# A change to a kernel

A Trainium2 kernel in raw Bass. Each change is traced through the code before it is run; then its result is given, and at the end why.

## The inputs

From the reference program:

~~~python
D_MODEL = 1024
BATCH = 1
SEQ = 512
DEPTH = 1
D_MIX = D_MODEL
D_REC = D_MIX // 2
D_ATT = D_MIX - D_REC
N_LRU_BLOCKS = 8
LRU_BLOCK = D_REC // N_LRU_BLOCKS
LRU_C = 8.0
CONV_WIDTH = 4
HEAD_DIM = 64
N_HEADS = D_ATT // HEAD_DIM
DILATED_PATTERNS = ((128, 1), (512, 4), (2048, 16))
ROPE_THETA = 10000.0
NORM_EPS = 1e-6
NEG_INF = -1e30
D_IN_PROJ = 2 * D_REC + 4 * D_ATT
SPLIT_IDX = (D_REC, 2 * D_REC, 2 * D_REC + D_ATT, 2 * D_REC + 2 * D_ATT, 2 * D_REC + 3 * D_ATT)
GRID_W = 64
CTX_LEN = 256
N_BRANCH = 3
BRANCH_WIDTH = D_MODEL // 2
POOL_WINDOWS = (2, 4, 8, 16)
POOL_GROUPS = len(POOL_WINDOWS)
POOL_GROUP_DIM = BRANCH_WIDTH // POOL_GROUPS
DIFF_HEAD_DIM = 64
DIFF_HEADS = BRANCH_WIDTH // (2 * DIFF_HEAD_DIM)
DIFF_V_DIM = 2 * DIFF_HEAD_DIM
DIFF_QK_WIDTH = DIFF_HEADS * 2 * DIFF_HEAD_DIM
DIFF_V_WIDTH = DIFF_HEADS * DIFF_V_DIM
ROPE_AXIS_FREQS = DIFF_HEAD_DIM // 4
Q_BLOCK = 128
RWKV_HEAD = 64
RWKV_HEADS = BRANCH_WIDTH // RWKV_HEAD
DECAY_LORA = 64
def setup_inputs(seed=0):
    out = dict(first_inputs(seed))
    for name, value in second_inputs(seed + 1).items():
        if name != "x":
            out[name + "_2"] = value
    return out
def setup_inputs(seed=0):
    import zlib
    import numpy as np
    out = dict(_drawn_inputs(seed))
    spreads = {}
    factors = {'conv_b': 3.531,
     'b_rg_a': 8.0,
     'b_rg_x': 8.0,
     'norm1_g_2': 4.24,
     'norm2_g_2': 3.234,
     'pool_scale_2': 3.405,
     'q_norm_g_2': 8.0,
     'k_norm_g_2': 8.0,
     'lambda_qk_2': 4.548,
     'subln_g_2': 27.596,
     'decay_w2_2': 6.55,
     'aaa_a0_2': 2.711,
     'aaa_a2_2': 3.628,
     'k_k_2': 22.417,
     'k_a_2': 3.399,
     'gn_w_2': 43.028,
     'gn_b_2': 64.0}
    for name, (base, spread) in spreads.items():
        noise = np.random.default_rng([zlib.crc32(name.encode()), seed]).standard_normal(out[name].shape)
        drawn = base * np.exp(spread * noise) if base else spread * noise
        out[name] = jnp.asarray(drawn.astype(out[name].dtype))
    for name, factor in factors.items():
        out[name] = (out[name] * factor).astype(out[name].dtype)
    return out
~~~

## The kernel

This version passes the check below. Parts that the changes do not touch are left out, as marked.

~~~python
import math
from contextlib import ExitStack
import numpy as np
import concourse.bass as bass
from concourse import mybir
F = mybir.dt.float32
I32 = mybir.dt.int32
U32 = mybir.dt.uint32
ALU = mybir.AluOpType
ACT = mybir.ActivationFunctionType
AX = mybir.AxisListType.X
D = 1024
# ... lines 13 to 34 left out
NPARAM = _o
# ... lines 36 to 48 left out
CONSTS, NCONST = offsets(CONST_SPEC)
# ... lines 50 to 67 left out
class Line:
# ... lines 69 to 73 left out
    def wait_ge(self, *tokens):
        for sem, value in tokens:
            if value > self.seen.get(id(sem), 0):
                self.seen[id(sem)] = value
                self.e.wait_ge(sem, value)
# ... lines 79 to 86 left out
    def mark(self, *name):
        self.at[name] = self.n
# ... lines 89 to 115 left out
    def ts(self, out, a, s1, s2, op0, op1=None):
        self.begins()
        if s2 is None:
            return self.ends(self.e.tensor_scalar(out, a, s1, None, op0))
        return self.ends(self.e.tensor_scalar(out, a, s1, s2, op0, op1))
# ... lines 121 to 138 left out
    def turn(self, out, a):
        self.begins()
        return self.ends(self.e.transpose(out, a))
    def scan(self, out, d0, d1):
        self.begins()
        return self.ends(self.e.tensor_tensor_scan(out, d0, d1, 0.0, ALU.mult, ALU.add))
    def max8(self, out, a):
        self.begins()
        return self.ends(self.e.max(out, a))
    def index8(self, out, m, a):
        self.begins()
        return self.ends(self.e.max_index(out, m, a))
    def act(self, out, a, func, **kw):
        self.begins()
        return self.ends(self.e.activation(out, a, func, **kw))
    def mm(self, out, lhs, rhs, start, stop):
        return self.ends(self.e.matmul(out, lhs, rhs, start=start, stop=stop))
    def tr(self, out, a, ident):
        return self.ends(self.e.transpose(out, a, ident))
class Psum:
    def __init__(self, tile):
        self.tile, self.place, self.freed = tile, {}, {}
        self.begin()
    def begin(self):
        self.who, self.turn = [None] * 8, {}
    def take(self, ring, *name):
        i = self.turn.get(ring, 0)
        self.turn[ring] = i + 1
        banks = ring[i % len(ring)]
        banks = banks if isinstance(banks, tuple) else (banks,)
        tokens = [t for b in banks if self.who[b] is not None for t in self.freed.get(self.who[b], ())]
        for b in banks:
            self.who[b] = name
        if len(banks) == 1:
            self.place[name] = self.tile[:, banks[0], :]
        else:
            self.place[name] = self.tile[:, banks[0]:banks[-1] + 1, :].rearrange("p a b -> p (a b)")
        return tokens
    def __getitem__(self, name):
        return self.place[name if isinstance(name, tuple) else (name,)]
    def free(self, token, *name):
        self.freed[name] = (token,)
class Late:
    def __init__(self):
        self.pend = []
    def step(self):
        self.pend = [g for g in self.pend if next(g, 0) != 0]
    def add(self, g):
        self.step()
        if next(g, 0) != 0:
            self.pend.append(g)
    def drain(self):
        while self.pend:
            self.step()
class Arena:
    def __init__(self, tile, n, top=0):
        self.t, self.n, self.top = tile, n, top
    def get(self, w, dt=None, **dims):
        a = self.t[:, self.top:self.top + w]
        self.top += w
        assert self.top <= self.n, (self.top, self.n)
        if dt is not None:
            a = a.bitcast(dt)
        if dims:
            names = " ".join(dims)
            a = a.rearrange(f"p ({names}) -> p {names}", **dims)
        return a
def bc(ap, n):
    return ap.unsqueeze(2).broadcast_to([128, ap.shape[1], n])
def bm(ap, n):
    return ap.unsqueeze(1).broadcast_to([128, n, ap.shape[1]])
ALL8 = (0, 1, 2, 3, 4, 5, 6, 7)
MBANK = (7,)
GBANK = (5,)
BRBANK = (0, 1, 3, 4, 5, 7)
LBANK = (0, 1, 2, 3, 4, 5, 6)
ABANK = (1, 2, 3, 4, 0)
OBANK = (5, 6)
YTBANK = (2,)
SPAIR = ((0, 1), (2, 3))
# ... lines 219 to 225 stand in the diff
        self.slot = {c: n % len(bufs) for n, c in enumerate(order)}
        self.before = {c: order[n - len(bufs)] for n, c in enumerate(order) if n >= len(bufs)}
    def buf(self, c):
        return self.bufs[self.slot[c]]
    def count(self, c):
        return self.counts[self.slot[c]]
    def landed(self, c):
        return self.count(c)["w", c]
MAIN_CHUNKS = [0, 1, 2, 3, 6, 7, 8, 9, 10, 11, 4, 5, *range(14, 24), 12, 13, 24, 25, *range(26, 34), *range(40, 45)]
FIRST_GATES = 3
TENSOR_STEPS = """
p1.00 p1.10 gate gate gate gate gate g1.00 gate g2.00 gate gate gate g1.10 gv.000 x1.00 a.000 kn0.00 g2.10 gate gate gv.100 u1.00 a.100 x1.10 kn0.10
kn1.00 u1.10 x2.00 gate p1.01 kn1.10 x2.10 gate p1.11 u2.00 gate x3.00 gate u3.00 gate x4.00 gate u2.10 u4.00 gate x5.00 gate x3.10 u5.00 gate gate
g1.01 s.000 u3.10 gate m.000 g2.01 gate gv.001 x4.10 a.001 x1.01 u4.10 kn0.01 s.001 u1.01 x5.10 kn1.01 gate u5.10 p1.02 g1.11 s.100 m.001 y.00 g2.11
x2.01 gate m.100 gv.010 x1.11 a.010 gv.101 kn0.11 a.101 u1.11 u2.01 kn1.11 gate x3.01 p1.12 u3.01 gate x4.01 gate x2.11 gate s.101 u4.01 u2.11 gate
m.101 x3.11 y.10 x5.01 gate gv.110 u5.01 a.110 u3.11 gate gate g1.02 s.010 x4.11 gate m.010 g2.02 gate gv.011 u4.11 a.011 x1.02 x5.11 kn0.02 s.011
gate u5.11 u1.02 kn1.02 g1.12 co.02 s.110 m.011 y.01 g2.12 m.110 x2.02 gate gv.111 gv.020 a.111 a.020 x1.12 kn0.12 s.111 p1.03 u1.12 m.111 y.11 gate
gv.120 u2.02 a.120 gate x3.02 gate u3.02 kn1.12 co.12 gate x2.12 x4.02 gate p1.13 u4.02 gate u2.12 x5.02 gate x3.12 u5.02 gate g1.03 s.020 u3.12 gate
m.020 gate g2.03 gate gate gv.021 x1.03 a.021 x4.12 kn0.03 u1.03 s.021 u4.12 kn1.03 co.03 x5.12 x2.03 gate u5.12 p1.04 g1.13 s.120 m.021 y.02 m.120
x1.13 gv.030 u2.03 a.030 u1.13 gv.121 gate a.121 x3.03 g2.13 gate s.121 gate m.121 y.12 kn0.13 gv.130 kn1.13 a.130 co.13 u3.03 x2.13 gate p1.14 x4.03
gate u2.13 u4.03 gate x3.13 x5.03 gate u3.13 u5.03 gate gate gate g1.04 s.030 x4.13 gate m.030 g2.04 gate u4.13 gv.031 x1.04 a.031 x5.13 kn0.04 gate
u5.13 s.031 u1.04 g1.14 s.130 kn1.04 co.04 gate m.130 x1.14 p1.05 gv.131 u1.14 a.131 m.031 y.03 g2.14 x2.04 gv.040 gate a.040 s.131 kn0.14 kn1.14
u2.04 gate co.14 m.131 x3.04 y.13 p1.15 u3.04 gv.140 gate a.140 x4.04 x2.14 gate u2.14 u4.04 gate x5.04 gate u5.04 gate gate x3.14 g1.05 u3.14 s.040
gate m.040 g2.05 gate x4.14 gv.041 gate u4.14 a.041 x1.05 x5.14 kn0.05 s.041 gate u5.14 u1.05 kn1.05 g1.15 s.140 co.05 x2.05 m.041 m.140 g2.15 y.04
gv.141 x1.15 a.141 kn0.15 gv.050 u1.15 s.141 a.050 kn1.15 gate co.15 x2.15 u2.05 m.141 x3.05 u2.15 y.14 x3.15 u3.05 gv.150 f.04 a.150 u3.15 x4.05 f.14
gate x4.15 gate gate gate gate gate u4.15 u4.05 f.04 x5.15 f.14 gate u5.15 x5.05 gate s.150 u5.05 gate s.050 m.150 gate gv.151 m.050 a.151 gate gv.051
s.151 a.051 gate s.051 m.151 y.15 end.1 m.051 gate y.05 end.0 gate gate gate
"""
VECTOR_STEPS = """
a.000 ls.00 a.100 p2.00 p3.00 ls.10 g1.00 p2.10 p3.10 g2.00 g1.10 x1.00 g2.10 u1.00 x1.10 u1.10 x2.00 x2.10 ls.01 u2.00 x3.00 p2.01 u3.00 p3.01 x4.00
ls.11 u4.00 u2.10 x5.00 p2.11 p3.11 x3.10 u5.00 g1.01 u3.10 m.000 g2.01 x4.10 x1.01 u4.10 u1.01 x5.10 u5.10 g1.11 m.001 g2.11 m.100 x1.11 x2.01 ls.02
u1.11 u2.01 x3.01 p2.02 u3.01 p3.02 x4.01 x2.11 ls.12 u4.01 u2.11 m.101 x5.01 x3.11 p2.12 p3.12 u5.01 u3.11 g1.02 m.010 x4.11 g2.02 u4.11 x5.11 x1.02
u5.11 u1.02 g1.12 m.110 m.011 g2.12 x2.02 co.02 x1.12 u1.12 m.111 ls.03 u2.02 p2.03 x3.02 p3.03 u3.02 x2.12 x4.02 co.12 u4.02 ls.13 x5.02 u2.12 x3.12
u5.02 p2.13 p3.13 g1.03 m.020 g2.03 u3.12 x1.03 x4.12 u1.03 u4.12 co.03 x5.12 x2.03 u5.12 g1.13 m.021 ls.04 x1.13 m.120 u1.13 u2.03 p2.04 p3.04 g2.13
m.121 x3.03 co.13 u3.03 x2.13 x4.03 ls.14 u2.13 u4.03 x3.13 x5.03 p2.14 p3.14 u5.03 u3.13 g1.04 x4.13 m.030 g2.04 u4.13 x5.13 x1.04 u5.13 u1.04 g1.14
co.04 m.130 x1.14 u1.14 ls.05 m.031 g2.14 x2.04 p2.05 p3.05 u2.04 co.14 m.131 x3.04 u3.04 ls.15 x4.04 x2.14 p2.15 u4.04 x5.04 p3.15 u5.04 u2.14 x3.14
g1.05 m.040 u3.14 g2.05 x4.14 u4.14 x5.14 x1.05 u5.14 u1.05 g1.15 m.140 x2.05 m.041 g2.15 y.04 x1.15 f.04 u1.15 f.04 co.05 co.15 x2.15 u2.05 m.141
x3.05 u2.15 f.04 y.14 x3.15 u3.05 f.14 x4.05 u3.15 f.14 x4.15 f.04 f.14 f.14 f.04 f.14 u4.15 x5.15 u4.05 u5.15 x5.05 u5.05 m.150 m.050 y.15 m.151
end.1 y.05 m.051 end.0
"""
SCALAR_STEPS = """
w.00 p1.00 gate p2.00 w.10 p1.10 gate p2.10 gate a.000 kn.00 kn.10 w.01 gate p1.01 p2.01 w.11 p1.11 gate a.100 p2.11 gate s.000 a.001 kn.01 s.001 w.02
p1.02 s.100 gate a.010 kn.11 p2.02 w.12 p1.12 a.101 gate s.101 p2.12 a.110 gate s.010 a.011 kn.02 s.011 s.110 gate a.111 a.020 s.111 w.03 p1.03 p2.03
kn.12 a.120 gate w.13 p1.13 p2.13 gate s.020 gate a.021 kn.03 s.021 w.04 p1.04 s.120 y.02 p2.04 a.121 a.030 s.121 gate y.12 kn.13 a.130 w.14 p1.14
p2.14 gate s.030 gate a.031 kn.04 s.130 s.031 w.05 p1.05 p2.05 a.131 gate a.040 s.131 kn.14 y.03 y.13 w.15 p1.15 p2.15 a.140 gate s.040 gate a.041
kn.05 s.041 s.140 a.141 kn.15 s.141 a.050 gate f.04 a.150 f.14 gate f.04 f.14 gate s.150 s.050 a.151 s.151 end.1 a.051 gate s.051 end.0 gate
"""
def steps(text):
    for s in text.split():
        name, at = (s.split(".") + [""])[:2]
        yield (name, *map(int, at), *[0] * (3 - len(at)))
def build(nc, T_):
    def internal(name, shape, dt=F):
        return nc.dram_tensor(name, shape, dt, kind="Internal").ap()
    mods1 = internal("mods1", (3072,))
    mods2 = internal("mods2", (2, 6144))
    xd = internal("xd", (128, 4096))
    kd = [internal(f"kd{i}", (128, w)) for i, w in enumerate((2048, 3072, 3072))]
    gd = internal("gd", (24, 128, 512))
    brd = internal("brd", (2, 128, 2048))
    fd = internal("fd", (S, D))
    out_rows = T_["out"].rearrange("o s d -> (o s) d")
    out_d = T_["out"].rearrange("o (t p) d -> p (o t) d", p=128)
    x_in = T_["x"].rearrange("o (t p) d -> p (o t) d", p=128)
    ctx_in = T_["ctx_2"].rearrange("o (t p) d -> p (o t) d", p=128)
    fdv = fd.rearrange("(t p) d -> p t d", p=128)
    ctx = ExitStack()
    with ctx:
        A_ = ctx.enter_context(nc.sbuf_tensor("arena", [128, NCOL], F))
        PSUM = ctx.enter_context(nc.psum_tensor("psum", [128, 8, 512], F))
        def sem(n):
            return ctx.enter_context(nc.semaphore(n))
        T, V, A, G, Y = Line(sem("s_pe"), False), Line(sem("s_dve"), True), Line(sem("s_act"), True), \
            Line(sem("s_pool"), True), Line(sem("s_sp"), False)
        ps = Psum(PSUM)
        counts = []
        def dma(name):
            counts.append(Count(sem("d_" + name)))
            return counts[-1]
        d_par, d_cst, d_x, d_bias, d_lnc, d_pos, d_wbd, d_na = [
            dma(n) for n in ("par", "cst", "x", "bias", "lnc", "pos", "wbd", "na")]
        d_mod = [dma(f"mod{i}") for i in range(3)]
        d_g1, d_n1, d_n3, d_tb, d_xd, d_br, d_rw, d_gn = [
            dma(n) for n in ("g1", "n1", "n3", "tb", "xd", "br", "rw", "gn")]
# ... lines 310 to 322 left out
        cst, par, eps = ar.get(NCONST), ar.get(NPARAM), ar.get(4)
# ... lines 324 to 340 left out
        VN, GB = [ar.get(2048, t=4, s=512) for _ in range(2)]
# ... lines 342 to 367 left out
        tmd = [ar.get(512) for _ in range(4)]
        B1, st2 = ar.get(2048, m=4, s=512), ar.get(64)
# ... lines 370 to 373 left out
        ATN = [tmd[0], tmd[1]]
# ... lines 375 to 426 left out
        c4 = lambda n: slice(128 * n, 128 * n + 128)
# ... lines 428 to 542 left out
        def pre_scalar():
# ... lines 544 to 552 left out
            for i in range(4):
                A.act(sq1, X[:, i, :], ACT.Square, accum_out=small1[:, i:i + 1])
            A.wait_ge(V["eps"])
            A.act(small1[:, 12:16], small1[:, 0:4], ACT.Sqrt, bias=eps[:, 0:1], scale=1.0 / D).then_inc("sq1")
# ... lines 557 to 569 left out
        def pre_vector():
# ... lines 571 to 575 left out
            V.zero(eps[:, 0:1], value=EPS)
            V.zero(eps[:, 1:2], value=GN_EPS)
            V.zero(eps[:, 2:3], value=0.0).then_inc("eps")
# ... lines 579 to 630 left out
        def proj1_scalar():
            for t, (c, m) in enumerate(PROJ1):
                if t == 1:
# ... lines 634 to 637 left out
                    A.act(lw[2], lw[1], ACT.Exp).then_inc("lw2")
# ... lines 639 to 738 left out
        squares, norm = [GB[:, m, :] for m in range(4)], VN[:, 0, :]
        def lru_tensor(t):
# ... lines 741 to 745 left out
            if t == 9:
                T.wait_ge(*ps.take(ALL8, "rs"))
                for m in range(4):
                    T.wait_ge(A["rsq", m])
                    T.mm(ps["rs"], ones, squares[m], m == 0, m == 3)
                T.then_inc("rs")
        def lru_scalar(t):
            m = t - 1
            if 0 <= m < 4:
# ... lines 755 to 760 left out
                A.act(a_, r_, ACT.Exp, scale=lw[7][:, m:m + 1])
# ... lines 762 to 767 left out
            if t == 8:
                A.wait_ge(V["ya", 3])
                for m in range(4):
                    A.act(squares[m], XC[:, m, :], ACT.Square).then_inc("rsq", m)
            if t == 10:
                A.wait_ge(T["rs"])
                A.act(norm, ps["rs"], ACT.Sqrt, bias=eps[:, 0:1], scale=1.0 / 512).then_inc("rsr")
# ... lines 775 to 857 left out
        def att_scalar():
            for x in range(len(IT1) + 3):
                if x < len(IT1):
# ... lines 861 to 866 left out
                    A.act(Pb[x % 3][:, 0:n], Sb[x % 3][:, 0:n], ACT.Exp, bias=st1[:, 56 + x % 3:57 + x % 3],
                          accum_out=st1[:, a:a + 1]).then_inc("p1", x)
# ... lines 869 to 875 left out
                if x in (11, 19, 27, 34):
                    i = (x - 11) // 8 if x < 34 else 3
                    A.wait_ge(V["yg", i])
                    A.act(sqj, YB[i % 2], ACT.Square, accum_out=st1[:, 40 + i:41 + i])
                if x in (12, 20, 28, 34):
                    i = (x - 12) // 8 if x < 34 else 3
                    A.act(st1[:, 44 + i:45 + i], st1[:, 40 + i:41 + i], ACT.Sqrt, bias=eps[:, 0:1],
# ... lines 883 to 942 left out
        def out1_tensor():
            T.wait_ge(V["yan"])
            for i in range(4):
# ... lines 946 to 955 left out
                for n in TURNS.get(i, ()):
                    T.wait_ge(V["h2", n])
                    turn8("f2", n, ht2[NORMS.index(n) % 2], ALL8)
# ... lines 959 to 969 left out
        def out1_scalar():
            def rms(x, n):
                A.act(sq2, x, ACT.Square, accum_out=nst[:, n:n + 1])
                A.act(nst[:, 16 + n:17 + n], nst[:, n:n + 1], ACT.Sqrt, bias=eps[:, 0:1], scale=1.0 / D).then_inc("nst", n)
# ... lines 974 to 991 left out
        def out1_vector():
            def normed(x, n, g, b):
                h, k = ht2[NORMS.index(n) % 2], NORMS.index(n)
# ... lines 995 to 1031 left out
        raw_of = {"q": lambda m: tmd[2 * (m % 2)], "k": lambda m: tmd[2 * (m % 2)], "kc": lambda m: KD[:, m, 0:256]}
        sq_of = {"q": lambda m: tmd[2 * (m % 2) + 1], "k": lambda m: tmd[2 * (m % 2) + 1],
                 "kc": lambda m: tmd[2 * (m % 2)][:, 0:256]}
# ... lines 1035 to 1046 left out
        def proj2_tensor():
# ... lines 1048 to 1051 left out
            def normed(n, m):
                yield
                w = wide(n)
                T.wait_ge(A["sq", n, m], *ps.take(ALL8, "bs", n, m))
# ... lines 1056 to 1079 left out
            T.mark("end2")
        def proj2_scalar():
            def normed(n, m):
# ... lines 1083 to 1088 left out
                A.act(sq_of[n](m), ps["p2", n, m][:, 0:w], ACT.Square).then_inc("sq", n, m)
                yield
                A.wait_ge(T["bs", n, m])
                A.act(sq_of[n](m), ps["bs", n, m][:, 0:w], ACT.Sqrt, bias=eps[:, 0:1], scale=1.0 / 64).then_inc("rt", n, m)
                ps.free(A.last(), "bs", n, m)
            late = Late()
            A.wait_ge(*end1())
            for n, m in TILES2:
                if n == "pool":
                    A.wait_ge(T["p2", n, m], V["pz"])
                    A.act(PP[:, m, 8:520], ps["p2", n, m], ACT.Copy).then_inc("pool", m)
                    ps.free(A.last(), "p2", n, m)
                    late.step()
                    if m == 3:
                        A.wait_ge(V["lq"])
                        A.act(small[:, 42:44], small[:, 40:42], ACT.Exp).then_inc("lq")
                elif n == "v":
                    A.wait_ge(T["p2", n, m])
                    A.act(VD[:, m, :], ps["p2", n, m], ACT.Copy).then_inc("v2", m)
                    ps.free(A.last(), "p2", n, m)
                    late.step()
                else:
                    late.add(normed(n, m))
            late.drain()
            A.mark("end2")
        def proj2_vector():
            def pooled(m):
                w, u = 2 << m, PP[:, m, :]
                V.wait_ge(A["pool", m])
                if m:
                    V.wait_ge(T["pw", m - 1])
                src, step, n, j = u, 1, 528, 0
                while step < w:
                    dst = pt[j % 2]
                    n2_ = n - step
                    V.tt(dst[:, 0:n2_], src[:, 0:n2_], src[:, step:step + n2_], ALU.add)
                    src, n, step, j = dst, n2_, step * 2, j + 1
                o, dst = 8 - w // 2, pt[j % 2]
                V.wait_ge(d_rope["rope"])
                V.tt(dst[:, 0:512], src[:, o:o + 512], RP["cnt"][:, m * 512:(m + 1) * 512], ALU.mult)
                V.tt(dst[:, 0:512], dst[:, 0:512], u[:, 8:520], ALU.subtract).then_inc("pool", m)
                yield
                V.wait_ge(T["pw", m])
                V.ts(B0[:, m, :], ps["pw", m], P["pscale"][:, m:m + 1], None, ALU.mult).then_inc("b0", m)
                ps.free(V.last(), "pw", m)
            def normed(n, m):
                w, raw, sq = wide(n), raw_of[n](m), sq_of[n](m)
                yield
                V.wait_ge(A["rt", n, m])
                V.rec(sq, sq)
                V.stt(raw, ps["p2", n, m][:, 0:w], P["qn" if n == "q" else "kn"], sq, ALU.mult, ALU.mult).then_inc("nrm", n, m)
                ps.free(V.last(), "p2", n, m)
                if n == "kc":
                    return
                yield
                o = QD[:, m, :] if n == "q" else KD[:, m, 256:768]
                V.tt(o, raw, RP["cos2"], ALU.mult)
                V.wait_ge(T["rot2", n, m])
                V.tt(sq, ps["rot2", n, m], RP["sin2"], ALU.mult)
                ps.free(V.last(), "rot2", n, m)
                V.tt(o, o, sq, ALU.add).then_inc("qk", n, m)
            late = Late()
            V.wait_ge(*end1())
            V.zero(PP).then_inc("pz")
            for n, m in TILES2:
                if n == "v":
                    late.step()
                    continue
                late.add(pooled(m) if n == "pool" else normed(n, m))
                if (n, m) == ("pool", 3):
                    V.ts(P["qn"], P["qn"], 0.125, None, ALU.mult)
                    V.wait_ge(d_tb["sub"])
                    V.tt(lqb[:, 0:64], lqb[:, 0:64], lqb[:, 64:128], ALU.mult)
                    V.tt(lqb[:, 128:192], lqb[:, 128:192], lqb[:, 192:256], ALU.mult)
                    V.red(small[:, 40:41], lqb[:, 0:64], ALU.add)
                    V.red(small[:, 41:42], lqb[:, 128:192], ALU.add).then_inc("lq")
                    V.wait_ge(A["lq"])
                    V.tt(lamc, small[:, 42:43], small[:, 43:44], ALU.subtract)
                    V.ts(lamc, lamc, 0.8 - 0.6 * math.exp(0.0), None, ALU.add)
            late.drain()
            V.mark("end2")
        IT2 = [(i, h) for i in range(4) for h in range(4)]
        NX = len(IT2)
        LAM1 = 1.0 - (0.8 - 0.6 * math.exp(0.0))
        def diff_gpsimd():
            G.wait_ge(V["b1", 3])
            G.dma(brd[1], B1.rearrange("p m s -> p (m s)"), d_br.up("b1"))
# ... lines 1176 to 1182 stand in the diff
            def entry(fi, ks):
                if ks[0] == 0:
                    T.wait_ge(W.landed(30), *ps.take(FBANK, "p3", fi))
                for k in ks:
# ... lines 1187 to 1201 stand in the diff
                        T.tr(ps["pt2", x - 2][:, c4(j)], Pm[(x - 2) % 3][0][:, c4(j)], ident)
                    T.then_inc("pt2", x - 2)
# ... lines 1204 to 1223 stand in the diff
                    for mp in range(2):
                        total = (sum0(*IT2[x]), st2[:, 8 + o:9 + o])[mp]
                        A.wait_ge(V["m2", x, mp])
                        if x > 2:
                            A.wait_ge(T["pt2", x - 3])
                        if IT2[x][1] == 0 and i > 1:
                            A.wait_ge(V["yv", i - 2])
                        A.act(Pm[x % 3][mp], ps["s2", x, mp][:, 0:768], ACT.Exp, bias=st2[:, o + mp:o + mp + 1],
                              accum_out=total).then_inc("e2", x, mp)
                        ps.free(A.last(), "s2", x, mp)
                if 0 <= x - 2 < NX:
                    A.wait_ge(T["pt2", x - 2])
                    if x > 3:
                        A.wait_ge(T["pv2", x - 4])
                    A.act(AT[(x - 2) % 2], ps["pt2", x - 2][:, 0:768], ACT.Copy).then_inc("pt2", x - 2)
# ... lines 1239 to 1245 stand in the diff
                    if i > 1:
# ... lines 1247 to 1257 stand in the diff
                    A.act(st2[:, 36:40], st2[:, 52:56], ACT.Sqrt, scale=1.0 / 128).then_inc("yd", i)
            A.mark("end3")
        def diff_vector():
            def out(i):
                V.wait_ge(T["tb", i])
                V.cp(B1[:, :, c4(i)], q4(ps["tb", i])).then_inc("b1", i)
                ps.free(V.last(), "tb", i)
            for x in range(NX + 5):
                if x < NX:
                    o = 4 * (x % 2)
                    for mp in range(2):
                        V.wait_ge(T["s2", x, mp])
                        if x > 1:
                            V.wait_ge(A["e2", x - 2, mp])
                        V.red(st2[:, o + mp:o + mp + 1], ps["s2", x, mp][:, 0:768], ALU.max, negate=True).then_inc("m2", x, mp)
                if 0 <= x - 1 < NX:
                    o, p = 4 * ((x - 1) % 2), Pm[(x - 1) % 3]
                    rc = st2[:, 16 + o:17 + o]
                    V.wait_ge(A["e2", x - 1, 1])
# ... lines 1277 to 1297 stand in the diff
        TILES3 = [(30 + fi // 4, fi % 4, fi) for fi in range(15)]
        has_c = lambda fi: fi not in (0, 1, 2, 3, 14)
        end3 = lambda: (T["end3"], V["end3"], A["end3"], d_br["b1"], d_xd["x"])
        GJ = [(n, m) for n in range(3) for m in range(8)]
        def gate_load(i):
            n, m, h_ = i // 16, i // 2 % 8, i % 2
            if i > 2:
                Y.wait_ge(T["gw", i - 3])
            src = T_["w"][34 + 2 * n + m // 4, :, 1024 * (m % 4) + 512 * h_:1024 * (m % 4) + 512 * h_ + 512]
            Y.dma(GP3[i % 3].rearrange("p k n -> p (k n)"), src, d_gw[i % 3].up(i))
        def proj3_sync():
            for c in (30, 31, 32, 33):
                load(c)
            Y.dma(EB0, T_["w"][45], WE.count((0, 0)).up("w", (0, 0)))
            Y.wait_ge(*end3())
            for i in range(3):
                gate_load(i)
        def proj3_gpsimd():
            G.wait_ge(*end3())
            for dst, n in ((W2, "decay_w2"), (A2, "aaa_a2"), (G2, "gate_w2"), (MK, "masks")):
                G.dma(dst, T_[n], d_rw.up(n))
        def proj3_tensor():
            def values(fi):
                for hf in range(2):
                    T.wait_ge(V["sh", fi], *ps.take(ALL8, "vt", fi, hf))
                    for q in range(4 - 2 * hf):
                        T.tr(ps["vt", fi, hf][:, c4(q)], vt[fi % 2][:, c4(4 * hf + q)], ident)
                    T.then_inc("vt", fi, hf)
                return
                yield
            def keys(m):
                for hf, (o, n) in enumerate(((0, 512), (512, 256))):
                    T.wait_ge(A["kq", m], *ps.take(ALL8, "kb", m, hf))
                    T.mm(ps["kb", m, hf][:, 0:n], C["blk64"], kt[m % 2][:, o:o + n], True, True).then_inc("kb", m, hf)
                return
                yield
            late = Late()
            for c, m, fi in TILES3:
                T.wait_ge(W.landed(c))
                w = wk(c)
                if has_c(fi):
                    T.wait_ge(*ps.take(ALL8, "p3c", fi))
                    for k in range(8):
                        T.mm(ps["p3c", fi][:, 0:256], w[:, k, c4(m)], hc(k), k == 0, k == 7)
                    T.then_inc("p3c", fi)
                if fi > 1:
                    T.wait_ge(*ps.take(ALL8, "p3", fi))
                    for k in range(8):
                        T.mm(ps["p3", fi], w[:, k, c4(m)], hl(k), k == 0, k == 7)
                    T.then_inc("p3", fi)
                if m == 3 or fi == 14:
                    T.mark("w", c)
                late.step()
                if 4 <= fi < 8:
                    late.pend.append(keys(fi - 4))
                if 8 <= fi < 12:
                    late.pend.append(values(fi))
            late.drain()
            T.mark("end4")
        def proj3_scalar():
            def values(fi):
                for hf in range(2):
                    n = 4 - 2 * hf
                    A.wait_ge(T["vt", fi, hf])
                    A.act(VR[:, 4 * hf:4 * hf + n, c4(fi - 8)], ps["vt", fi, hf][:, 0:n * 128].rearrange("p (q s) -> p q s", q=n),
                          ACT.Copy)
                    ps.free(A.last(), "vt", fi, hf)
                return
                yield
            def keys(m):
                A.wait_ge(V["kk0", m])
                A.act(kt[m % 2], KK[:, m, :], ACT.Square).then_inc("kq", m)
                yield
                for hf, (o, n) in enumerate(((0, 512), (512, 256))):
                    A.wait_ge(T["kb", m, hf])
                    A.act(kt[m % 2][:, o:o + n], ps["kb", m, hf][:, 0:n], ACT.Sqrt, bias=eps[:, 2:3])
                    ps.free(A.last(), "kb", m, hf)
                A.then_inc("kr", m)
            late = Late()
            A.wait_ge(*end3(), V["pz3"])
# ... lines 1378 to 1499 left out
        def finish_scalar(c, st, n):
# ... lines 1501 to 1503 left out
            A.act(st[:, 16:24], st[:, 8:16], ACT.Sqrt, bias=eps[:, 1:2], scale=1.0 / 64).then_inc("fr", c)
# ... lines 1505 to 1538 left out
        def rec_tensor(step, d, n, h_, fin):
# ... lines 1540 to 1611 left out
            elif step == "a":
                p, b = B.halves[h_], ps["x0", d, n, h_]
                T.wait_ge(T["gv", d, n, h_], V["mp", d, 2 * n + h_])
# ... lines 1615 to 1666 left out
        def rec_scalar(step, d, n, h_, fin):
# ... lines 1668 to 1679 left out
            elif step == "p2":
# ... lines 1681 to 1684 left out
                if n:
                    A.wait_ge(V["ar", d, n - 1], V["kb0", d, n - 1])
                    if n > 2:
                        A.wait_ge(V["mp", d, 2 * n - 4])
                L8, own_ = B.L.rearrange("p m (c t) -> p (m c) t", c=2), B.Lr[:, :, 1 - d:65 - d]
                A.act(own_, L8, ACT.Exp, scale=-KAPPA)
                A.act(B.ex, B.L, ACT.Exp, scale=KAPPA)
# ... lines 1692 to 1751 left out
        def rec_vector(step, d, n, h_, fin):
            B, c = recs[d], recs[d].order[n]
            GB, GK, AR, TT = B.GB[n % 2], B.GK[n % 2], B.AR[n % 2], B.TT[n % 2]
# ... lines 1755 to 1840 left out
            elif step == "a":
                if (n, h_) == (0, 0):
                    V.wait_ge(G["z", d])
                    V.zero(B.MP[0]).then_inc("mp", d, 0)
            elif step == "m":
# ... lines 1846 to 1849 left out
                if i < 12:
                    V.tt(B.MP[i % 4], m4(ps["x0", d, n, h_][:, 256:512]), B.MP[(i - 1) % 4], ALU.add)
                    ps.free(V.last(), "x0", d, n, h_)
                    V.tt(B.MP[i % 4], B.MP[i % 4], bc(B.DD[n % 3][:, :, B.halves[h_]], 64), ALU.mult).then_inc("mp", d, i)
# ... lines 1854 to 2046 left out
        def route_scalar():
# ... lines 2048 to 2052 left out
            def square(i, hf):
# ... lines 2054 to 2056 left out
                A.act(ht3[i % 2][:, 512 * hf:512 * hf + 512], X[:, i, 512 * hf:512 * hf + 512], ACT.Square, scale=1.0 / 32,
                      accum_out=ss[:, 4 * hf + i:4 * hf + i + 1])
# ... lines 2059 to 2066 left out
            for i in range(4):
# ... lines 2068 to 2072 left out
                A.then_inc("sq", i)
# ... lines 2074 to 2079 left out
        def gating_scalar():
            A.wait_ge(V["gex"])
            A.act(gex, gex, ACT.Exp).then_inc("gex")
            A.wait_ge(V["dif"])
            A.act(exd, dif, ACT.Exp).then_inc("exd")
# ... lines 2085 to 2093 left out
        def route_vector():
# ... lines 2095 to 2102 left out
            def norm(i):
                V.wait_ge(A["sq", i])
# ... lines 2105 to 2326 left out
        def experts_tensor(T, V, A, ps, W_, xg, n, over_slots=lambda p: None):
# ... lines 2328 to 2345 left out
        def experts_vector(T, V, A, ps, n, first, yo, over_slots=iter(()), gating=lambda: None):
# ... lines 2347 to 2381 left out
        def experts_scalar(T, V, A, ps, n, gating=lambda: None):
# ... lines 2383 to 2659 left out
def constants():
# ... lines 2661 to 2667 left out
    s2 = (p // 32) * 32 + (p % 32 + 16) % 32
    c["perm2"][s2, p] = 1
# ... lines 2670 to 2693 left out
        before = (t < s) if d == 0 else (t > s)
# ... lines 2695 to 2747 left out
~~~

## The check

Each version is built for the chip and then run in the instruction-level simulator with its race detector on. The run must end, and the outputs must be finite and agree with the reference within bounds. A version can fail by a data race, a semaphore race, a deadlock, NaN or inf, wrong values, a read of memory that it has not written, or a refusal by the build. The simulator fills memory that was never written with NaN and refuses most reads of bytes that still belong to an earlier tile. The race detector takes semaphore waits and drains, with what follows from them, as order. Queue order serves between TensorE's matmuls and transposes, except in the row-tile case below; on another engine it does not order a compute instruction's write after an earlier compute instruction's read, whatever the distance. It also counts as data races, when nothing orders them, two engines on one PSUM bank and 32-partition quadrant, reads included; two matmuls from different row tiles of one tiling mode into one bank and quadrant; and two Pool instructions in which different Q7 cores both read or both write the same 16 partitions, the cores being counted from each operand's start partition. A wait on an engine's compute instruction covers its earlier compute instructions. Most reads of SBUF or PSUM bytes last written under another tensor's name are refused, padding included.

## Change 1, to the kernel above

~~~diff
--- before.py
+++ after.py
@@ -219,7 +219,8 @@
 TPAIR = ((4, 5),)
 YBANK = (6,)
 XBANK = (7,)
-FBANK = (0, 1)
+FBANK = (7, 1)
+LASTBANK = (0,)
 class Stream:
     def __init__(self, bufs, counts, order):
         self.bufs, self.counts = bufs, counts
@@ -1176,7 +1177,7 @@
         sum0 = lambda i, h: st2[:, 44 + 4 * (i % 2) + h:45 + 4 * (i % 2) + h]
         def diff_tensor():
             def out(i):
-                T.wait_ge(V["yd", i], *ps.take(XBANK, "tb", i))
+                T.wait_ge(V["yd", i], *ps.take(XBANK if i < 2 else LASTBANK, "tb", i))
                 for q in range(4):
                     T.tr(ps["tb", i][:, c4(q)], ATN[i % 2][:, c4(q)], ident)
                 T.then_inc("tb", i)
@@ -1187,15 +1188,17 @@
                     T.mm(ps["p3", fi], wk(30)[:, k, c4(fi)], hl(k), k == 0, k == 7)
                 if ks[-1] == 7:
                     T.then_inc("p3", fi)
-            T.wait_ge(V["end2"], A["end2"])
+            T.wait_ge(V["end2"])
             for x in range(NX + 3):
                 if x < NX:
                     i, h = IT2[x]
                     for mp in range(2):
-                        T.wait_ge(*ps.take(SPAIR, "s2", x, mp))
+                        T.wait_ge(*ps.take(TPAIR if (x, mp) == (1, 0) else SPAIR, "s2", x, mp))
                         b, r = ps["s2", x, mp], slice(64 * mp, 64 * mp + 64)
                         T.mm(b[:, 0:512], QD[r, h, c4(i)], KD[r, h, 0:512], True, True)
                         T.mm(b[:, 512:768], QD[r, h, c4(i)], KD[r, h, 512:768], True, True).then_inc("s2", x, mp)
+                if x == NX:
+                    entry(0, range(0, 4))
                 if 0 <= x - 2 < NX:
                     T.wait_ge(V["mix2", x - 2], *ps.take(TPAIR, "pt2", x - 2))
                     for j in range(6):
@@ -1204,20 +1207,29 @@
                 if 0 <= x - 3 < NX:
                     i, h = IT2[x - 3]
                     if h == 0:
-                        T.wait_ge(*ps.take(YBANK, "o2", i))
+                        T.wait_ge(A["end2"], *ps.take(YBANK, "o2", i))
                     T.wait_ge(A["pt2", x - 3])
                     for j in range(6):
                         T.mm(ps["o2", i][:, c4(h)], AT[(x - 3) % 2][:, c4(j)], VD[:, j, c4(h)], j == 0, j == 5)
                     T.then_inc("pv2", x - 3)
-                if x % 4 == 1 and x >= 9:
+                if x in (11, 15, 17):
                     out((x - 9) // 4)
-                if x > NX:
-                    entry(0, range(0, 4) if x == NX + 1 else range(4, 8))
-            entry(1, range(8))
+                if x == NX + 1:
+                    entry(0, range(4, 8))
+                if x == NX + 2:
+                    entry(1, range(0, 4))
+            entry(1, range(4, 8))
             out(3)
             T.mark("end3")
         def diff_scalar():
+            A.act(st2[:, 60:61], eps[:, 0:1], ACT.Exp)
             A.wait_ge(T["end2"], V["end2"], d_br["b0"])
+            def squares(i, qs):
+                y, sq = ATN[i % 2], tmd[2]
+                for q in qs:
+                    A.act(sq[:, c4(q)], y[:, c4(q)], ACT.Square, accum_out=st2[:, 32 + q:33 + q])
+                if qs[-1] == 3:
+                    A.mark("y2", i)
             for x in range(NX + 4):
                 if x < NX:
                     o, i = 4 * (x % 2), IT2[x][0]
@@ -1239,7 +1251,7 @@
                     ps.free(A.last(), "pt2", x - 2)
                 if 0 <= x - 3 < NX and IT2[x - 3][1] == 3:
                     i = IT2[x - 3][0]
-                    y, sq = ATN[i % 2], tmd[2]
+                    y = ATN[i % 2]
                     A.wait_ge(T["pv2", x - 3])
                     if i > 0:
                         A.wait_ge(V["yv", i - 1])
@@ -1247,11 +1259,12 @@
                         A.wait_ge(T["tb", i - 2])
                     A.act(y, ps["o2", i], ACT.Copy)
                     ps.free(A.last(), "o2", i)
-                    for q in range(4):
-                        A.act(sq[:, c4(q)], y[:, c4(q)], ACT.Square, accum_out=st2[:, 32 + q:33 + q])
-                    A.mark("y2", i)
-                if 0 <= x - 4 < NX and IT2[x - 4][1] == 3:
-                    i = IT2[x - 4][0]
+                    if i > 1:
+                        squares(i, range(4))
+                if x in (7, 8, 11, 12):
+                    squares((x - 7) // 4, (range(0, 2), range(2, 4))[(x - 7) % 4])
+                if x in (9, 13, 15, 19):
+                    i = (9, 13, 15, 19).index(x)
                     A.wait_ge(V["yv", i])
                     if i > 0:
                         A.wait_ge(V["yd", i - 1])
@@ -1277,21 +1290,21 @@
                     V.rec(rc, st2[:, 8 + o:9 + o])
                     V.stt(rc, sum0(*IT2[x - 1]), lamc, rc, ALU.mult, ALU.mult)
                     V.stt(p[0], p[1], rc, p[0], ALU.mult, ALU.subtract).then_inc("mix2", x - 1)
-                if 0 <= x - 4 < NX and IT2[x - 4][1] == 3:
-                    i = IT2[x - 4][0]
+                if x in (9, 13, 15, 19):
+                    i = (9, 13, 15, 19).index(x)
                     s4 = st2[:, 44 + 4 * (i % 2):48 + 4 * (i % 2)]
                     V.wait_ge(A["y2", i])
                     V.tt(s4, s4, s4, ALU.mult)
                     V.stt(st2[:, 52:56], s4, 128.0 * EPS, st2[:, 32:36], ALU.mult, ALU.add).then_inc("yv", i)
-                if 0 <= x - 5 < NX and IT2[x - 5][1] == 3:
-                    i = IT2[x - 5][0]
+                if x in (10, 14, 16, 20):
+                    i = (10, 14, 16, 20).index(x)
                     y = ATN[i % 2]
                     y4 = y.rearrange("p (h d) -> p h d", h=4)
                     V.wait_ge(A["yd", i])
                     V.rec(st2[:, 40:44], st2[:, 36:40])
                     V.tt(y4, y4, bc(st2[:, 40:44], 128), ALU.mult)
                     V.stt(y, y, -LAM1, SUB, ALU.mult, ALU.mult).then_inc("yd", i)
-                if x % 4 == 2 and x >= 10:
+                if x in (12, 16, 18):
                     out((x - 10) // 4)
             out(3)
             V.mark("end3")
~~~

### Trace

1. The diff in order.
 - `FBANK` goes from (0, 1) to (7, 1), and `LASTBANK = (0,)` is new.
 - `out(i)` in `diff_tensor` takes bank 7 for i < 2 and bank 0 for i = 2, 3.
 - The opening wait of `diff_tensor` drops `A["end2"]`, which reappears before each `o2` take.
 - `s2` for (x, mp) = (1, 0) takes `TPAIR`, banks 4 and 5.
 - `entry(0)` is split over x = 16 and 17, `entry(1)` over x = 18 and after the loop. `out` now runs on TensorE at x = 11, 15, 17.
 - `diff_scalar` gains an Exp into `st2[:, 60:61]` and a helper `squares`. For i = 0, 1 the squares move to x = 7, 8 and 11, 12. The Sqrt for i = 0 to 3 moves to x = 9, 13, 15, 19.
 - `diff_vector` moves the `yv` step to x = 9, 13, 15, 19, the `yd` step to x = 10, 14, 16, 20, and `out` to x = 12, 16, 18.

2. Does dropping `A["end2"]` let TensorE overwrite a bank still being read, or read unwritten SBUF? Each bank's last proj2 owner carries a freed token: `bs`, pool and v tiles from ScalarE, the others from VectorE. `take` waits on it. For q and k, the `p2` free follows `V.wait_ge(A["rt", n, m])`, which is later on ScalarE than the Square that reads the same bank. The QD and KD results shown are VectorE writes, covered by `V["end2"]`. VD is written by ScalarE and first read by `pv2` at x = 3, where h = 0 and `T.wait_ge(A["end2"], ...)` stands just before. This place closes.

3. `s2` banks by hand. (0,0) takes 0-1, (0,1) takes 2-3, (1,0) takes 4-5, (1,1) takes 0-1, (2,0) takes 2-3, (2,1) takes 0-1. From there mp 0 always has 2-3 and mp 1 has 0-1. Can two row tiles meet in one bank? `r = slice(64 * mp, 64 * mp + 64)` changes the row tile on banks 0-1 between (0,0) and (1,1), and on banks 2-3 between (0,1) and (2,0). The Trainium skill's PSUM page says that row tiles sharing a bank need software synchronization. The take of (1,1) waits for the free by `e2`(0,0), which comes after `m2`(0,0) and so after that `s2` completed. (2,0) waits for `e2`(0,1) likewise. Ordered. The `pt2` of 0 at x = 2 takes 4-5 and waits for `e2`(1,0), which needs only `m2`(1,0). No stall there.

4. The new Exp writes column 60 of `st2`, which is 64 wide. The printed uses reach columns 0-56. It reads `eps[:, 0:1]`, written long before and already waited for by ScalarE. Whether another phase-2 buffer overlays `st2` is in left-out arena lines; the printed lines show no clash.

5. The moved squares, by ScalarE trip. i = 0: the copy to `ATN[0]` is at x = 6, columns 0-1 at x = 7, columns 2-3 at x = 8, and `A.mark("y2", 0)` comes at the end of x = 8. i = 1: copy at x = 10, squares at x = 11 and 12. i = 2: all at x = 14. i = 3: all at x = 18. The Sqrts at 9, 13, 15, 19 follow, and the last trip of `range(NX + 4)` is 19, so none is lost. The index formulas give (7-7)//4 = 0 and (11-7)//4 = 1, with halves 0 and 1. Correct as arithmetic.

6. Which waits depend on `yv`? The unchanged ScalarE section contains
 `if IT2[x][1] == 0 and i > 1: A.wait_ge(V["yv", i - 2])`
 ahead of `A.act(Pm[x % 3][mp], ps["s2", x, mp][:, 0:768], ACT.Exp, ...)`. It protects `sum0`, whose columns 44-47 serve i = 0 and i = 2. IT2[8] = (2, 0), so at x = 8 ScalarE waits for `yv` 0 before issuing `e2`(8, 0).

7. Where does VectorE now produce `yv` 0? In trip x = 9, and in this order within the trip: the two `m2`(9, mp) reductions; then for x - 1 = 8, `V.wait_ge(A["e2", x - 1, 1])`, that is `e2`(8, 1); then `mix2` 8; only then `V.wait_ge(A["y2", 0])` and the `.then_inc("yv", 0)`. So `yv` 0 needs `e2`(8, 1) complete, while ScalarE's `e2`(8, 0) and `e2`(8, 1) both sit behind the wait for `yv` 0.

8. Could the wait be elided or met early? `Line.wait_ge` skips a value only if it is not above `seen`. Just before, ScalarE has waited at most for `m2`(8, 0), from VectorE's trip 8. `yv` 0 counts later than `m2`(9, 1) and `mix2` 8 on the same VectorE semaphore, so its value is larger and the wait is emitted. No other VectorE increment can raise the count, since VectorE itself stands at `e2`(8, 1) or earlier.

9. A second cycle exists in the same trip. `yv` 0 also needs `y2` 0, which ScalarE marks after columns 2-3 are squared at the end of its x = 8, again behind the `yv` 0 wait. In the version before, `y2` 0 came at x = 6 and `yv` 0 at VectorE x = 7 (x - 4 = 3), whose only `e2` need was `e2`(6, 1). So the wait at x = 8 was satisfiable there. The new schedule delays both sides past it.

10. Does TensorE break the cycle? It runs x = 8 and then wants free banks for `s2`(9, 0) and (9, 1). The latter needs banks 0-1 freed by `e2`(8, 1), so VectorE may stop already at the `s2`(9, 1) wait. Either way all three engines wait for ScalarE. The same shape would recur at x = 12, where `yv` 1 is needed but made at VectorE x = 13.

11. Remaining places, briefly. `entry(0)` at x = 16 takes bank 7 after `tb` 1, which VectorE frees in its trip 16. `entry(1)` at x = 18 takes bank 1 after `s2`(15, 1) was freed. `tb` 2 at x = 17 takes bank 0, and `tb` 3 waits for the free of `tb` 2 in VectorE's trip 18. These close, though they are not reached.

12. Weighing. Nothing found before trip 8 is a race or an unwritten read. The cycle ScalarE `e2`(8) → `yv` 0 → VectorE `e2`(8, 1) and `y2` 0 → ScalarE holds on every schedule, because each engine's order is fixed in the code. The forecast is a hang in the differential attention loop at x = 8, before any later bank move matters.

Verdict before the run: it deadlocks (chance of passing: 2 in 100).

### Result

The version deadlocked.

~~~text
DeadlockException: Deadlock detected!
simulate(): machine quiescent with 21 timeline(s) still parked — deadlock:
  Core 0: DVE waits for PE, PE waits for ACT, ACT waits for DVE.
  The program has branches, so an instruction said to be still to come may never run.
  Core 0: DVE is stuck at I-11299 (EventSemaphore, just before kernel.py:135): s_pe (Sem100) is 268 and must be >= 269. PE I-1756 (Matmult, kernel.py:155) would add 1, but comes 1 instruction after I-1755, where PE is stuck; 636 more instructions would add to it.
  Core 0: PE is stuck at I-1755 (Matmult, kernel.py:155): s_act (Sem102) is 225 and must be >= 226. ACT I-14725 (Activation, kernel.py:153) would add 1, but comes 1 instruction after I-14724, where ACT is stuck; 584 more instructions would add to it.
  Core 0: ACT is stuck at I-14724 (EventSemaphore, just before kernel.py:153): s_dve (Sem101) is 420 and must be >= 427. DVE I-11300 (TensorReduce, kernel.py:135) would add 1, but comes 1 instruction after I-11299, where DVE is stuck; 1055 more instructions would add to it.
  Core 0: SP is stuck at I-16907 (DMACopy, kernel.py:107): s_pe (Sem100) is 268 and must be >= 309. PE I-1756 (Matmult, kernel.py:155) would add 1, but comes 1 instruc
~~~

## Trying a fix

Steps 6, 7 and 9 found it: s_act 226 is `e2`(8, 0), wanted by `s2`(9, 0); s_dve 427 is `yv` 0, six increments past `m2`(9, 0). Step 10's x = 12 twin shares the cause. Separate `sum0` columns per i remove the need for both waits.

~~~diff
--- before.py
+++ after.py
@@ -1175,5 +1175,6 @@
             G.wait_ge(V["b1", 3])
             G.dma(brd[1], B1.rearrange("p m s -> p (m s)"), d_br.up("b1"))
-        sum0 = lambda i, h: st2[:, 44 + 4 * (i % 2) + h:45 + 4 * (i % 2) + h]
+        sum_at = lambda i: 44 + 4 * (i % 2) - 20 * (i // 2)
+        sum0 = lambda i, h: st2[:, sum_at(i) + h:sum_at(i) + h + 1]
         def diff_tensor():
             def out(i):
@@ -1239,6 +1240,4 @@
                         if x > 2:
                             A.wait_ge(T["pt2", x - 3])
-                        if IT2[x][1] == 0 and i > 1:
-                            A.wait_ge(V["yv", i - 2])
                         A.act(Pm[x % 3][mp], ps["s2", x, mp][:, 0:768], ACT.Exp, bias=st2[:, o + mp:o + mp + 1],
                               accum_out=total).then_inc("e2", x, mp)
@@ -1293,5 +1292,5 @@
                 if x in (9, 13, 15, 19):
                     i = (9, 13, 15, 19).index(x)
-                    s4 = st2[:, 44 + 4 * (i % 2):48 + 4 * (i % 2)]
+                    s4 = st2[:, sum_at(i):sum_at(i) + 4]
                     V.wait_ge(A["y2", i])
                     V.tt(s4, s4, s4, ALU.mult)
~~~

The sums of i = 0 to 3 get columns 44, 48, 24 and 28 onward, so no sum is overwritten before its `yv`, and ScalarE reaches `e2`(8) and `e2`(12) without waiting for a later VectorE trip. Columns 24 to 31 have no other printed use. The later `yv`, `yd` and `tb` waits all point back. The remaining risk is the early Exp and the moved banks against left-out lines. Chance of passing: 87 in 100.

The patched version passed the check.

The pass confirms that the cycle at x = 8 and its twin at x = 12 are gone; the patched version was not run on a chip. The patch cures the fault: with four column sets, the dropped wait has no reuse left to guard. It costs eight more `st2` columns and gives up no part of the change. "all point back" is inexact: the Sqrts at x = 9, 13, 15 and 19 each wait for a `yv` of VectorE's same trip, which needs only work that ScalarE does before that Sqrt.

## Why change 1 failed

No engine passes an unmet wait, so a wait cannot be met when its producer needs, directly or through another engine, work queued behind that wait. Here `yv` 0 follows `m2`(9, 0) on VectorE, which needs `s2`(9, 0), whose banks wait for `e2`(8, 0), and that stands behind ScalarE's wait for `yv` 0. Before the change, `yv` 0 in trip 7 and `y2` 0 in trip 6 kept the reuse wait satisfiable. The Trainium skill's page on debugging hangs lists unsatisfiable semaphore waits as a cause, so a chip would hang too.

The trace in hindsight. The forecast of a deadlock at x = 8 was right. Steps 6 and 7 decided it.

Step 10, "VectorE may stop already at the `s2`(9, 1) wait", is false. VectorE stops one wait earlier, at `s2`(9, 0), whose banks 2-3 await the free by `e2`(8, 0). The same step's "all three engines wait for ScalarE" is also wrong: TensorE waits for ScalarE, VectorE for TensorE, and ScalarE for VectorE.

Step 1 says that the Sqrt, `yv` and `yd` steps move without limiting this to two groups. Only groups 0 and 1 move; groups 2 and 3 keep their old trips, 15 and 19 for the Sqrt and `yv`, 16 and 20 for `yd`. Likewise VectorE's `out(2)` keeps x = 18.

Step 4, "columns 0-56", is false. Apart from the new column 60, the highest printed slice, `st2[:, 52:56]`, ends at column 55. Its doubt about an overlay rested on left-out lines; the patched version keeps the Exp into column 60 and passes, which settles it for the check.

To carry over. When a change delays a producer in software-pipelined loops on several engines, find every wait on that token, including unchanged buffer-reuse waits, and check that neither the producer nor anything before it on its engine needs, directly or through another engine, work queued behind that wait.
